# A change to a kernel

A Trainium2 kernel in raw Bass. Each change is traced through the code before it is run; then its result is given, and at the end why.

## The inputs

From the reference program:

~~~python
D_MODEL = 1024
BATCH = 1
SEQ = 256
DEPTH = 2
N_EVEN = (DEPTH + 1) // 2
N_ODD = DEPTH // 2
N_VRES = max(N_EVEN - 1, 0)
MIX_HALF = D_MODEL // 2
RW_WIDTH = MIX_HALF
RW_HEAD_DIM = 64
RW_HEADS = RW_WIDTH // RW_HEAD_DIM
RW_DECAY_RANK = 64
RW_ICLR_RANK = 64
RW_GATE_RANK = 128
RW_VRES_RANK = 32
RW_SHIFT_COLS = 3 * RW_WIDTH + RW_DECAY_RANK + RW_ICLR_RANK + RW_GATE_RANK
RW_SPLITS = (RW_WIDTH, 2 * RW_WIDTH, 3 * RW_WIDTH, 3 * RW_WIDTH + RW_DECAY_RANK,
             3 * RW_WIDTH + RW_DECAY_RANK + RW_ICLR_RANK)
RW_LN_EPS = 64e-5
POOL_WIDTH = MIX_HALF
POOL_WINDOWS = (2, 4, 8, 16)
POOL_GROUPS = len(POOL_WINDOWS)
POOL_GROUP_DIM = POOL_WIDTH // POOL_GROUPS
EVEN_IN = RW_SHIFT_COLS + POOL_WIDTH
EVEN_MIX = RW_WIDTH + POOL_WIDTH
DA_WIDTH = MIX_HALF
DA_HEAD_DIM = 64
DA_VALUE_DIM = 2 * DA_HEAD_DIM
DA_HEADS = DA_WIDTH // DA_VALUE_DIM
DA_QK_COLS = DA_HEADS * 2 * DA_HEAD_DIM
ROPE_THETA = 10000.0
Q_BLOCK = 128
SUBLN_EPS = 1e-5
S5_WIDTH = MIX_HALF
def setup_inputs(seed=0):
    out = dict(first_inputs(seed))
    for name, value in second_inputs(seed + 1).items():
        if name != "x":
            out[name + "_2"] = value
    return out
def setup_inputs(seed=0):
    import zlib
    import numpy as np
    out = dict(_drawn_inputs(seed))
    spreads = {}
    factors = {'rw_a0': 2.94,
     'rw_ln_g': 3.434,
     'rw_ln_b': 2.908,
     'da_q_norm': 4.146,
     'da_k_norm': 6.255,
     'da_lam_q1': 3.899,
     'da_lam_k1': 5.083,
     'da_subln': 4.423,
     's5_a_re': 64.0,
     's5_a_im': 24.928,
     's5_log_step': 23.016,
     's5_b_re': 25.064,
     's5_b_im': 30.112,
     's5_c_re': 25.528,
     's5_c_im': 28.512,
     'moe_b_group': 3.385,
     'moe_b_expert': 3.596,
     'conv_b_2': 3.132,
     'd_skip_2': 6.34,
     'ssd_norm_w_2': 4.168,
     'norm_ffn_w_2': 2.98,
     'final_norm_w_2': 8.259}
    for name, (base, spread) in spreads.items():
        noise = np.random.default_rng([zlib.crc32(name.encode()), seed]).standard_normal(out[name].shape)
        drawn = base * np.exp(spread * noise) if base else spread * noise
        out[name] = jnp.asarray(drawn.astype(out[name].dtype))
    for name, factor in factors.items():
        out[name] = (out[name] * factor).astype(out[name].dtype)
    return out
~~~

## The kernel

This version passes the check below. Parts that the changes do not touch are left out, as marked.

~~~python
import math
from contextlib import ExitStack, contextmanager
import numpy as np
import concourse.bass as bass
from concourse import mybir
from concourse.alu_op_type import AluOpType as ALU
F32 = mybir.dt.float32
F32R = mybir.dt.float32r
ACT = mybir.ActivationFunctionType
AX = mybir.AxisListType
MUL, ADD, SUB, MAX, MIN = ALU.mult, ALU.add, ALU.subtract, ALU.max, ALU.min
T = 256
NSLOT = 6
FEW = 3
SLOT = 4096
NE = 32
NA = 21640
STAGES = ["even", "moe0", "odd", "moe1", "hyb0", "ffn0", "hyb1", "ffn1", "fin"]
# ... lines 19 to 26 left out
CAP = 32
# ... lines 28 to 37 left out
    for st in stages:
# ... lines 39 to 43 left out
        if st in ("moe0", "moe1"):
# ... lines 45 to 54 left out
        if st in ("hyb0", "hyb1"):
# ... lines 56 to 65 left out
        if st in ("ffn0", "ffn1"):
# ... lines 67 to 74 left out
def tile_table(chunks):
    tiles, first = [], {}
# ... lines 77 to 79 left out
        first[name] = len(tiles)
# ... lines 81 to 94 left out
class Signal:
    def __init__(self, k, sem):
        self.k, self.sem, self.n, self.total = k, sem, 0, 0
    def up(self, *names):
        self.n += 1
        for name in names:
            self.k.at[name] = (self.sem, self.n)
        return self.sem, 1
    def now(self):
        return self.sem, self.n
class Banks:
    def __init__(self, ps, order):
        self.ps, self.order = ps, list(order)
        self.clear()
        self.of = {}
# ... lines 110 to 116 left out
        self.of[name] = b
# ... lines 118 to 137 left out
def bc(v, shape):
    return v.broadcast_to(list(shape))
def half2(p):
    return p.rearrange("p (a b) -> p a b", a=2)
class Kernel:
    def __init__(self, nc, ctx, Wd, Pd, x_in, out_d, stages):
        self.stages, self.Wd, self.Pd, self.x_in, self.out_d = stages, Wd, Pd, x_in, out_d
        def sb(name, n, t=F32):
            return ctx.enter_context(nc.sbuf_tensor(name, [128, n], t))
        def sem(name):
            return ctx.enter_context(nc.semaphore(name))
        self.X = sb("x", 2048)[:, :].rearrange("p (t d) -> p t d", t=2)
# ... lines 150 to 152 left out
        self.FLAG = ctx.enter_context(nc.sbuf_tensor("flag", [128, 2], mybir.dt.int32))
        with nc.sbuf_tensor("arena", [128, NA], F32) as arena:
# ... lines 155 to 158 left out
        with nc.sbuf_tensor("ring2", [128, (NSLOT - FEW) * SLOT + 2048], F32) as ring2:
# ... lines 160 to 167 left out
        self.banks, self.low, self.high = (Banks(self.ps, range(*r)) for r in ((0, 8), (0, 4), (4, 8)))
# ... lines 169 to 174 left out
        self.sig = {(st, e): Signal(self, sem(f"{st}_{e}")) for st in stages for e in ("pe", "dve", "act", "pool")}
# ... lines 176 to 178 left out
        for _, k, n in self.chunks:
# ... lines 180 to 186 left out
        first = split[0] if split else len(self.chunks)
        self.slot, self.freed, self.landing, self.place, held, turn = [], [], {}, {}, {}, 0
        order, aside = list(range(NSLOT)), self.aside(sem)
        for i, (name, k, n) in enumerate(self.chunks):
            if name in aside:
                area, landed, freed = aside[name]
                self.slot.append((landed, area[:, 0:k * n]))
                self.freed.append(freed)
                self.landing[name] = (landed, 16)
                continue
# ... lines 197 to 203 stand in the diff
            was, nth = held.get(s, (None, 0))
            self.freed.append(was and "free " + was)
            if name == "moe0_g0_3" or (s == 2 and was == "lora"):
                self.freed[-1] = "even mixed3"
            held[s] = (name, nth + 1)
            r, o = (ring, s) if s < FEW else (ring2, s - FEW)
            self.slot.append((self.s_slot[s], r[:, o * SLOT:o * SLOT + k * n]))
# ... lines 211 to 214 left out
        for l in range(2):
            ends = [i for i, c in enumerate(self.chunks) if c[0].startswith(f"moe{l}")]
# ... lines 217 to 221 left out
    def aside(self, sem):
        out = {}
        for st, before, done in (("moe0", "even", "even mixed3"), ("moe1", "odd", "odd z3")):
            if st in self.stages:
# ... lines 226 to 230 left out
                out[st + "_r"] = (r, sem(f"s_{st}_r"), done if st == "moe1" else None)
# ... lines 232 to 235 left out
        for banks in (self.banks, self.low, self.high):
            banks.clear()
        self.cut = {"a": 0, "v": 0}
    def keep(self, name, of):
        b = of.of[name]
        self.banks.of[name] = b
        for banks in (self.banks, self.low, self.high):
            if b in banks.order:
                banks.held[b] = name
    def after(self, name):
        if self.counting:
            return self.s_in, 1
        return self.at[name]
    def landed(self, name):
        return self.landing[name]
    def chunk(self, name):
        i = self.index[name]
        return self.slot[i][1].rearrange("p (k n) -> p k n", k=self.chunks[i][1])
    def source(self, i, n=None):
        _, k, m = self.chunks[i]
        return self.Wd[self.offs[i]:self.offs[i] + 128 * k * m].rearrange("(p n) -> p n", p=128)
    def consts(self, name):
        o, n, _ = self.coffs[name]
# ... lines 259 to 261 left out
    def par(self, name, i=0, n=1):
        at = PT[name][0]
        return self.PP[:, at + i:at + i + n]
    def stage_before(self, st):
        i = self.stages.index(st)
        return self.stages[i - 1] if i else None
    def stage_after(self, st):
        return (self.stages[self.stages.index(st) + 1:] + [None])[0]
    def ends(self, st):
        return [(s.sem, s.total) for (name, _), s in self.sig.items() if name == st and s.total]
class Area:
    def __init__(self, of, at=0, end=NA):
        self.of, self.at, self.end = of, at, end
# ... lines 275 to 285 left out
    before = K.stage_before(st)
# ... lines 287 to 295 left out
def bank(K, pe, name, of=None):
    p, was = (of or K.banks).take(name)
    if was is not None:
        pe.wait_ge(*K.after(was + " read"))
    return p
# ... lines 301 to 303 left out
C1, C2, C3 = 6.28125, 0.0019350051879882812, 3.0199159819568e-07
# ... lines 305 to 307 left out
    b, buf = Box(), Area(K.CS_T, 1408, 1946)
    (b.lr, b.st, b.rho, b.th, b.ph, b.kf, b.sn, b.cs, b.nr, b.ni, b.de, b.cr, b.ci, b.tp) = (buf(16) for _ in range(14))
    b.lm = buf(8)
    b.mx, b.sm, b.sl, b.sd = buf(16), buf(16), buf(1), buf(4)
    buf = Area(K.AR, s5_top() - 2048)
# ... lines 313 to 315 left out
def reduce2pi(v, S, dst, src, k):
    v.tensor_scalar(k, src, 1.0 / (2 * math.pi), MAGIC, MUL, ADD).then_inc(*S.up())
    v.wait_ge(*S.now())
    v.tensor_scalar(k, k, MAGIC, None, SUB).then_inc(*S.up())
    v.wait_ge(*S.now())
    less2pi(v, S, dst, src, k)
def less2pi(v, S, dst, src, k):
    v.scalar_tensor_tensor(out=dst, in0=k, scalar=-C1, in1=src, op0=MUL, op1=ADD).then_inc(*S.up())
    v.wait_ge(*S.now())
    v.scalar_tensor_tensor(out=dst, in0=k, scalar=-C2, in1=dst, op0=MUL, op1=ADD).then_inc(*S.up())
    v.wait_ge(*S.now())
    v.scalar_tensor_tensor(out=dst, in0=k, scalar=-C3, in1=dst, op0=MUL, op1=ADD).then_inc(*S.up())
    v.wait_ge(*S.now())
    v.tensor_scalar(dst, dst, 3.1415925, -3.1415925, MIN, MAX).then_inc(*S.up())
    v.wait_ge(*S.now())
def absolute(v, S, dst, src, name):
    v.scalar_tensor_tensor(out=dst, in0=src, scalar=-1.0, in1=src, op0=MUL, op1=MAX).then_inc(*S.up(name))
def sincos_act(K, a, S, sn, cs, r, mag, reduced, name):
    a.wait_ge(*K.after(reduced))
    a.activation(sn, r, ACT.Sin).then_inc(*S.up())
    a.activation(cs, mag, ACT.Sin, bias=K.par("hpi"), scale=-1.0).then_inc(*S.up(name))
def s5_pre_dve(K, v, st):
    S, b = K.sig[st, "dve"], s5_bufs(K)
    lm = b.lm
    def own():
        v.wait_ge(*S.now())
# ... lines 342 to 348 left out
    v.tensor_reduce(lm[:, 0:2], b.AG[:, 0:2, 0:64], AX.X, ADD).then_inc(*S.up("s5 lam"))
# ... lines 350 to 352 left out
    v.tensor_scalar(lm[:, 4:5], lm[:, 4:5], LAM_INIT, None, SUB).then_inc(*S.up())
    v.tensor_scalar(b.lr, K.par("s5_re", 0, 16), -1e-4, None, MIN).then_inc(*S.up())
# ... lines 355 to 369 left out
    v.tensor_scalar(b.nr, b.nr, 1.0, None, SUB).then_inc(*S.up())
# ... lines 371 to 390 left out
    for q in range(4):
# ... lines 392 to 398 left out
        v.tensor_scalar(b.KF, b.KF, MAGIC, None, SUB).then_inc(*S.up())
# ... lines 400 to 405 left out
def s5_pre_act(K, a, st):
    S, b = K.sig[st, "act"], s5_bufs(K)
# ... lines 408 to 410 left out
    a.activation(b.st, K.par("s5_ls", 0, 16), ACT.Exp).then_inc(*S.up("s5 step"))
# ... lines 412 to 421 left out
def norm_bufs(K, st):
    b, late = Box(), st[:3] in ("hyb", "ffn", "fin")
    area = Area(K.AR, NA - 2056 if late else 2048)
    b.ss, b.xn = area(8), area(2, 1024)
    b.end = area.at
    return b
def half_ready(K, e, st, t, n):
    before = K.stage_before(st)
    e.wait_ge(*(K.after(f"{before} X{t}{n}") if before else (K.s_in, 32)))
def after_moe(K, st):
    return (K.stage_before(st) or "moe")[:3] == "moe"
def squares_act(K, a, st, t, n):
    S, b = K.sig[st, "act"], norm_bufs(K, st)
    half_ready(K, a, st, t, n)
    cs, ss = slice(n * 512, (n + 1) * 512), [b.ss[:, i:i + 1] for i in (2 * t, 2 * t + 1, 4 + t)]
    a.activation(b.xn[:, t, cs], K.X[:, t, cs], ACT.Square, accum_out=ss[n]).then_inc(*S.up())
    a.wait_ge(*S.now())
    if n == 0:
        a.activation(ss[2], ss[0], ACT.Identity, bias=K.par("eps6"), scale=1.0 / 1024).then_inc(*S.up())
    else:
        a.activation(ss[2], ss[1], ACT.Sqrt, bias=ss[2], scale=1.0 / 1024).then_inc(*S.up(f"{st} root{t}"))
def root_ready_act(K, a, st):
    S = K.sig[st, "act"]
    if not K.stage_before(st):
        a.wait_ge(K.s_in, 32)
    a.activation(K.par("spare"), K.par("one"), ACT.Sqrt).then_inc(*S.up())
def scale_act(K, a, st, t):
    S, b = K.sig[st, "act"], norm_bufs(K, st)
    a.wait_ge(*K.after(f"{st} rstd{t}"))
    a.activation(b.xn[:, t, 512:1024], K.X[:, t, 512:1024], ACT.Copy, scale=b.ss[:, 6 + t:7 + t]).then_inc(
        *S.up(f"{st} xa{t}"))
def norm_act(K, a, st):
# ... lines 454 to 457 left out
    if after_moe(K, st):
        squares_act(K, a, st, 1, 1)
        scale_act(K, a, st, 0)
    else:
        scale_act(K, a, st, 0)
        squares_act(K, a, st, 1, 1)
    scale_act(K, a, st, 1)
def rstd_dve(K, v, st, t):
    S, b = K.sig[st, "dve"], norm_bufs(K, st)
    v.wait_ge(*K.after(f"{st} root{t}"))
    v.reciprocal(b.ss[:, 6 + t:7 + t], b.ss[:, 4 + t:5 + t]).then_inc(*S.up(f"{st} rstd{t}"))
def norm_half_dve(K, v, st, t):
    if st == "fin":
        fin_half_dve(K, v, st, t)
        return
    S, b = K.sig[st, "dve"], norm_bufs(K, st)
    rstd_dve(K, v, st, t)
# ... lines 475 to 482 stand in the diff
    norm_half_dve(K, v, st, 1)
def norm_pe(K, pe, st):
    S, b, ident = K.sig[st, "pe"], norm_bufs(K, st), K.par("ident", 0, 128)
    of, p = K.high if K.stage_before(st) == "odd" else K.banks, {}
    for t in range(2):
        for k in range(0, 8, 2):
            name = f"{st} nT{k}"
            if t == 0:
                p[k] = bank(K, pe, name, of)
                K.keep(name, of)
            if k == 0:
                pe.wait_ge(*K.after(f"{st} xv{t}"))
            elif k == 4:
                pe.wait_ge(*K.after(f"{st} xa{t}"))
            for kk in (k, k + 1):
                o = (kk - k) * 256 + t * 128
                r = pe.transpose(p[k][:, o:o + 128], b.xn[:, t, kk * 128:(kk + 1) * 128], ident)
            if t:
                r.then_inc(*S.up(name))
def norm_T_dve(K, v, st):
    S, g = K.sig[st, "dve"], "g_" + st
    norm_dve(K, v, st)
    for k in (0, 4):
        p = K.banks[f"{st} nT{k}"]
        v.wait_ge(*K.after(f"{st} nT{k}"))
        v.tensor_scalar(K.HT[:, k, :], p[:, 0:256], K.par(g, k), None, MUL).then_inc(*S.up())
        v.tensor_scalar(K.HT[:, k + 1, :], p[:, 256:512], K.par(g, k + 1), None, MUL).then_inc(
            *S.up(f"{st} nT{k} read"))
def norm_T_act(K, a, st):
    S, g = K.sig[st, "act"], "g_" + st
    norm_act(K, a, st)
    for k in (2, 6):
        p = K.banks[f"{st} nT{k}"]
        a.wait_ge(*K.after(f"{st} nT{k}"))
        a.activation(K.HT[:, k, :], p[:, 0:256], ACT.Copy, scale=K.par(g, k)).then_inc(*S.up())
        a.activation(K.HT[:, k + 1, :], p[:, 256:512], ACT.Copy, scale=K.par(g, k + 1)).then_inc(
            *S.up(f"{st} nT{k} read"))
def wait_features(K, pe, st, k):
    if k % 2 == 0:
        pe.wait_ge(*K.after(f"{st} nT{k} read"))
def moe_bufs(K, st):
# ... lines 524 to 533 stand in the diff
    b.SG = [buf(512) for _ in range(2)]
    b.HI = [buf(512) for _ in range(2)]
    b.HTr = [buf(4, 128) for _ in range(2)]
    b.SC = [buf(2, 128) for _ in range(2)]
    b.YS = [K.AR[:, i:i + 1024].rearrange("p (a b) -> p a b", a=2) for i in (0, 1024)]
# ... lines 539 to 585 stand in the diff
                for kk in range(2):
                    for j in range(4):
                        k = 2 * c + kk
                        r = pe.matmul(p[32 * j:32 * j + 32, :], xg[:, k, j * CAP:(j + 1) * CAP], w[:, kk * 4 + j, :],
                                      start=k == 0, stop=k == 7)
                r.then_inc(*S.up("free " + name, f"{st} {part}{q}"))
        p = bank(K, pe, f"{st} sT{q}")
        pe.wait_ge(*K.after(f"{st} weighed{q}"))
        for t in range(2):
            r = pe.transpose(p[:, t * 128:(t + 1) * 128], s[:, t, :], ident)
        r.then_inc(*S.up(f"{st} sT{q}"))
        p = bank(K, pe, f"{st} hT{q}")
        pe.wait_ge(*K.after(f"{st} u{q} read"))
        for k in range(4):
            r = pe.transpose(p[:, k * 128:(k + 1) * 128], b.HI[u][:, k * 128:(k + 1) * 128], ident)
# ... lines 601 to 606 stand in the diff
            name = f"{st}_d{q}_{k}"
            w = K.chunk(name)
            pe.wait_ge(*K.landed(name))
            for n in range(2):
                for j in range(4):
                    r = pe.matmul(ys[n][32 * j:32 * j + 32, :], b.HTr[u][:, k, j * CAP:(j + 1) * CAP],
                                  w[:, j, n * 512:(n + 1) * 512], start=k == 0, stop=k == 3)
            r.then_inc(*S.up("free " + name, f"{st} y{q}"))
        for t in range(2):
            for n in range(2):
                pe.wait_ge(*K.after(f"{st} y{q}{n} read"))
                p = bank(K, pe, f"{st} o{q}{n}{t}")
                pe.matmul(p, b.SC[u][:, t, :], b.YS[u][:, n, :], start=True, stop=True).then_inc(
                    *S.up(f"{st} o{q}{n}{t}"))
# ... lines 621 to 627 stand in the diff
    a.activation(b.p2, b.e2, ACT.Exp).then_inc(*S.up(st + " odds"))
    beside = s5_pre_act(K, a, st) if K.stage_after(st) == "odd" else iter(())
    for q in range(NE // 4):
        u = q % 2
        if q == NE // 4 - 1:
            flag = over_flag(K, a, st, l)
        a.wait_ge(*K.after(f"{st} g{q}"))
# ... lines 635 to 640 stand in the diff
        next(beside, None)
    over_act(K, a, st, l, flag)
def moe_dve(K, v, st):
# ... lines 644 to 702 stand in the diff
                        K.par("iota", 0, CAP).unsqueeze(1).unsqueeze(1).broadcast_to([128, 2, 4, CAP]),
                        ALU.is_equal).then_inc(*S.up(f"{st} onehot{q}"))
    def gathered(q):
        for k0 in (0, 4):
            v.wait_ge(*K.after(f"{st} x{q}{k0}"))
            v.tensor_tensor(b.XGs[q % 2][:, k0:k0 + 4, :],
                            K.banks[f"{st} x{q}{k0}"].rearrange("p (k n) -> p k n", k=4),
                            K.par("g_" + st, k0, 4).unsqueeze(2).broadcast_to([128, 4, 128]), MUL).then_inc(
                *S.up(f"{st} x{q}{k0} read"))
        own()
        v.tensor_tensor(b.SQs[q % 2], b.SQs[q % 2],
                        b.Gf[:, :, 4 * q:4 * q + 4].unsqueeze(3).broadcast_to([128, 2, 4, CAP]), MUL).then_inc(
# ... lines 715 to 717 left out
    v.tensor_reduce(b.gw, b.EX, AX.X, ADD).then_inc(*S.up())
    own()
    v.reciprocal(b.gw, b.gw).then_inc(*S.up())
    v.tensor_scalar(b.den, b.p2, 1.0, None, ADD).then_inc(*S.up())
    own()
    v.reciprocal(b.den, b.den).then_inc(*S.up())
    own()
    v.tensor_tensor(b.g1, b.gw, b.den, MUL).then_inc(*S.up())
# ... lines 726 to 746 stand in the diff
        if q == NE // 4 - 1:
            flag = over_flag(K, v, st, l)
        if q < NE // 4 - 1:
            own()
            one_hot(q + 1)
        v.wait_ge(*K.after(f"{st} u{q}"))
        v.wait_ge(*K.after(f"{st} g{q} read"))
# ... lines 754 to 780 left out
def over_flag(K, e, st, l):
    e.wait_ge(*K.after(st + " flag"))
    return e.value_load(K.FLAG[0:1, l:l + 1], min_val=0, max_val=1 << 20)
@contextmanager
def over_path(K, e, st, name, flag, hint=None):
# ... lines 786 to 795 left out
    dve, act, pe, _ = K.over[l]
# ... lines 797 to 800 left out
    b, (dve, act, done, dma), HT = over_bufs(K), K.over[l], K.HT
# ... lines 802 to 830 left out
def over_dve(K, v, st, l, flag):
    b, (done, act, pe, dma), G = over_bufs(K), K.over[l], kept_gates(K, l)
    with over_path(K, v, st, "dve", flag):
        for e in range(NE):
            v.wait_ge(act, e + 1)
            v.tensor_tensor(b.hi, K.ps[:, 4:8, 0:256], b.sg, MUL).then_inc(done, 1)
            for t in range(2):
                v.wait_ge(pe, 8 * e + 6 + 2 * t)
                v.scalar_tensor_tensor(out=K.X[:, t, :], in0=K.ps[:, 2 * t:2 * t + 2, :].rearrange("p n d -> p (n d)"),
                                       scalar=G[:, t, e:e + 1], in1=K.X[:, t, :], op0=MUL, op1=ADD).then_inc(done, 1)
        over_end(K, v, l)
def over_sp(K, sp, st, l):
    b, (dve, act, pe, dma) = over_bufs(K), K.over[l]
    first = K.index[st + "_g0_0"]
    with over_path(K, sp, st, "sp", over_flag(K, sp, st, l)):
        for e in range(NE):
# ... lines 847 to 849 left out
            for part, dst in ((0, b.wg), (4, b.wu), (8, b.wd)):
                for c in range(4):
                    o = K.offs[first + 12 * q + part + c]
                    src = K.Wd[o:o + 128 * SLOT].rearrange("(p k n) -> p k n", p=128, k=8 if part < 8 else 4)
                    if part < 8:
                        sp.dma_start(dst[:, 2 * c:2 * c + 2, :], src[:, j::4, :]).then_inc(dma, 16)
                    else:
                        sp.dma_start(dst[:, c, :], src[:, j, :]).then_inc(dma, 16)
# ... lines 858 to 863 left out
    b, cv, buf = Box(), K.consts("even_c"), Area(K.AR)
# ... lines 865 to 871 left out
    buf.at = base
# ... lines 873 to 908 left out
    h.G, h.G2T, h.GT, h.M1, h.M2, h.AT = h.H[0:6]
# ... lines 910 to 927 left out
def spread_heads(v, S, dst, src, mask, *names):
# ... lines 929 to 931 left out
    v.tensor_tensor(dst.rearrange("p c (h n) -> p c h n", h=2), s4, m4, MUL).then_inc(*S.up(*names))
def even_pe(K, pe, st):
    S, b = K.sig[st, "pe"], even_bufs(K)
# ... lines 935 to 937 left out
    def proj(i):
        pe.wait_ge(*K.landed(f"even_in{i}"))
        for j in range(0, 4 if i < 4 else 2, 2):
            for _ in proj_T_pe(K, pe, S, f"even_in{i}", j * 128, K.HT, 8, f"even u{i * 4 + j}", j == 2 or i == 4,
                               first=st if i == 3 and j == 0 else None):
# ... lines 943 to 954 left out
    pe.wait_ge(*K.landed("lora"))
# ... lines 956 to 979 left out
    def chunks(hp):
# ... lines 981 to 1002 left out
        for h, hf, nm in halves:
            p2 = bank(K, pe, nm + "C")
# ... lines 1005 to 1048 left out
        for h, hf, nm in halves:
            p, p2 = bank(K, pe, nm + "GX"), bank(K, pe, nm + "GT")
# ... lines 1051 to 1085 left out
        Vb, M2, AT, ST = (s.B[i] for i in (10, 4, 5, 13))
# ... lines 1087 to 1132 left out
def even_act(K, a, st):
    S, b = K.sig[st, "act"], even_bufs(K)
# ... lines 1135 to 1161 left out
    a.activation(b.TM2, b.TM2, ACT.Exp, scale=-0.5).then_inc(*S.up("even knorm"))
    proj(0)
    for g in (0, 2):
        a.wait_ge(*K.after(f"even p{g}"))
        for gg in range(2):
            a.activation(b.OT[:, 4 + g + gg, :], K.banks[f"even p{g}"][:, gg * 256:(gg + 1) * 256], ACT.Copy,
                         scale=K.par("pool_scale", g + gg)).then_inc(*S.up(f"even p{g} read"))
    proj(2)
    def chunks(hp):
# ... lines 1171 to 1177 left out
        a.activation(s.PV, s.PV, ACT.Exp, scale=-decay).then_inc(*S.up(f"even beside{hp}"))
        a.activation(s.PI, s.CU, ACT.Exp, scale=decay).then_inc(*S.up(f"even inverse{hp}"))
        a.activation(s.PT, s.CU, ACT.Exp, scale=-decay).then_inc(*S.up(f"even through{hp}"))
# ... lines 1181 to 1221 left out
        a.activation(b.RS[hp], K.banks[f"even var{hp}"][:, 0:256], ACT.Ln, bias=K.par("epsln"),
                     scale=1.0 / 64).then_inc(*S.up(f"even var{hp} read"))
# ... lines 1224 to 1228 left out
def even_dve(K, v, st):
    S, b = K.sig[st, "dve"], even_bufs(K)
    def own():
        v.wait_ge(*S.now())
    def tt(out, x, y, op, *names):
        v.tensor_tensor(out, x, y, op).then_inc(*S.up(*names))
    def spread(dst, src, mask, *names):
        spread_heads(v, S, dst, src, mask, *names)
    begin(K, v, st)
    norm_T_dve(K, v, st)
    def mix(f):
        M, U = b.M, b.U
# ... lines 1241 to 1249 left out
    src, dst = b.U[:, 14:18, :], W0
    v.wait_ge(*K.const_landed("even_c"))
    v.wait_ge(*K.after("even u16 read"))
    for lv in range(4):
# ... lines 1254 to 1258 left out
        src, dst = dst, (W1 if dst is W0 else W0)
# ... lines 1260 to 1292 left out
    def chunks(hp):
# ... lines 1294 to 1392 left out
        ST = s.B[13]
# ... lines 1394 to 1432 left out
    b.cosT, b.sinT, b.mask = cv[:, 0:256], cv[:, 256:512], cv[:, 512:768]
    b.RT, b.trow = cv[:, 768:896], cv[:, 896:1152]
    buf = Area(K.AR, 0, s5_top())
# ... lines 1436 to 1443 left out
    b.PR = []
# ... lines 1445 to 1454 left out
def proj_T_pe(K, pe, S, chunk, c0, rhs, n_k, name, freed, of=None, first=None):
# ... lines 1456 to 1474 left out
def odd_pe(K, pe, st):
    S, b = K.sig[st, "pe"], odd_bufs(K)
    ident, ones, ones64 = (K.par(n, 0, 128) for n in ("ident", "ones", "ones64"))
# ... lines 1478 to 1491 left out
        for part in range(2):
# ... lines 1493 to 1500 left out
        for i, (part, x) in enumerate(((0, b.TA), (1, b.TB), (1, b.Y[q % 2]), (0, b.Z[q % 2]))):
# ... lines 1502 to 1507 left out
        for _ in proj_T_pe(K, pe, S, f"odd_in{i}", j * 128, K.HT, 8, f"odd qk{i}{j}", j == 2, K.high):
# ... lines 1509 to 1516 left out
    def turn(i):
# ... lines 1518 to 1632 left out
def odd_act(K, a, st):
    S, b = K.sig[st, "act"], odd_bufs(K)
    def own():
        a.wait_ge(*S.now())
    if st not in K.stages[1:]:
        a.wait_ge(K.s_in, 32)
        for _ in s5_pre_act(K, a, st):
# ... lines 1640 to 1652 left out
    def rstd(i):
        for j in (0, 2):
# ... lines 1655 to 1657 left out
            a.activation(b.RS[:, j:j + 2, :], half2(K.high[f"odd qs{i}{j}"]), ACT.Ln, bias=K.par("eps6"),
                         scale=1.0 / 64).then_inc(*S.up(f"odd qs{i}{j} read"))
        own()
        a.activation(b.RS, b.RS, ACT.Exp, scale=-0.5).then_inc(*S.up(f"odd rs{i}"))
# ... lines 1662 to 1682 left out
    def head_rstd(j):
# ... lines 1684 to 1686 left out
        a.activation(b.RS[:, j:j + 2, :], half2(K.high[f"odd os{j}"]), ACT.Ln, bias=K.par("eps5"),
                     scale=1.0 / 128).then_inc(*S.up(f"odd os{j} read"))
# ... lines 1689 to 1710 left out
    a.activation(b.RS, b.RS, ACT.Tanh, scale=4 * GELU * 16 * 0.044715).then_inc(*S.up("odd tanh"))
# ... lines 1712 to 1733 left out
    S, b = K.sig[st, "dve"], odd_bufs(K)
    s = b.s
    def own():
        v.wait_ge(*S.now())
    def tt(out, x, y, op, *names):
        v.tensor_tensor(out, x, y, op).then_inc(*S.up(*names))
    if st not in K.stages[1:]:
        v.wait_ge(K.s_in, 32)
        for _ in s5_pre_dve(K, v, st):
# ... lines 1743 to 1886 left out
def split_tile(K, s):
    i, ks, cc, first, last = K.tiles[s]
# ... lines 1889 to 1893 left out
def cut_act(K, a, S, j):
    while K.cut["a"] <= j and K.cut["a"] < len(K.tiles):
        s = K.cut["a"]
        if K.tiles[s] is not None:
            name, w, hi, lo, first, last, double = split_tile(K, s)
# ... lines 1899 to 1904 left out
def cut_dve(K, v, S, j):
    while K.cut["v"] <= j and K.cut["v"] < len(K.tiles):
        s = K.cut["v"]
        if K.tiles[s] is not None:
            name, w, hi, lo, first, last, double = split_tile(K, s)
# ... lines 1910 to 1913 left out
def mm_cut(K, pe, S, out, j, name, first=None):
# ... lines 1915 to 1925 left out
def proj_pe(K, pe, S, j, name, fine=False, first=None):
    p = bank(K, pe, name)
    for n in range(2):
        for _ in mm_cut(K, pe, S, p[:, n * 256:(n + 1) * 256], j + n, name, None if n else first):
# ... lines 1930 to 1933 left out
def proj_beside(K, e, S, j, cut, todo=(), fine=False):
# ... lines 1935 to 1955 left out
    S, g = K.sig[st, "act"], "g_" + st
# ... lines 1957 to 1965 left out
        for kk in (k, k + 1):
# ... lines 1967 to 1970 left out
    S, g = K.sig[st, "dve"], "g_" + st
# ... lines 1972 to 1976 left out
        for kk in (k, k + 1):
# ... lines 1978 to 1985 left out
    b.cosT, b.sinT, b.tri = cv[:, 0:256], cv[:, 256:512], cv[:, 512:768]
# ... lines 1987 to 1992 left out
    buf = Area(K.AR)
    b.YH, b.YL = buf(16, 256, of=K.AR32), buf(16, 256, of=K.AR32)
    base = buf.at
    b.MG = buf(8, 256)
    buf.at = base
    r = b.ret = Box()
    r.T1, r.T2 = buf(2, 256), buf(2, 256)
# ... lines 2000 to 2006 left out
    buf.at = base
# ... lines 2008 to 2017 left out
    s.DT, s.CST, s.E1, s.E2 = (s.SQ[0:64, i, :] for i in range(4))
# ... lines 2019 to 2048 left out
def hyb_pe(K, pe, st):
    S, b = K.sig[st, "pe"], hyb_bufs(K, st)
    ones, ident = K.par("ones", 0, 128), K.par("ident", 0, 128)
# ... lines 2052 to 2063 left out
        for which in range(2):
# ... lines 2065 to 2149 left out
    def ssd_do(g):
        CV = s_.CVs[g % 2]
        def cum(hp):
# ... lines 2153 to 2200 left out
    for i in range(2):
        j = K.first_tile[f"{st}_wo{i}"]
        acc = [bank(K, pe, f"{st} wo{i}{t}") for t in range(2)]
        for kh in range(2):
# ... lines 2205 to 2208 left out
            for t in range(2):
                ts = slice(t * 128, (t + 1) * 128)
                for k in range(4):
                    kk = 4 * kh + k
# ... lines 2213 to 2217 left out
def hyb_act(K, a, st):
    S, b = K.sig[st, "act"], hyb_bufs(K, st)
    def own():
        a.wait_ge(*S.now())
# ... lines 2222 to 2227 left out
        for _ in range(later):
# ... lines 2229 to 2233 left out
        a.activation(o.RS, o.RS, ACT.Exp, scale=-0.5).then_inc(*S.up(f"{st} rs{name}"))
# ... lines 2235 to 2241 left out
        for which in range(2):
# ... lines 2243 to 2277 left out
    def gates(gn, dst):
        for i in range(2):
            c = K.first_tile[f"{st}_{gn}{i}"]
            for j in (0, 2):
                yield from proj_beside(K, a, S, c + j, cut_act)
                a.wait_ge(*K.after(f"{st} {gn}{i}{j}"))
                a.activation(dst[:, i * 4 + j:i * 4 + j + 2, :], half2(K.banks[f"{st} {gn}{i}{j}"]), ACT.Tanh,
                             scale=0.5).then_inc(*S.up(f"{st} {gn}{i}{j} read"))
# ... lines 2286 to 2302 left out
        a.activation(s_.E1, s_.E1, ACT.Exp, scale=-1.0).then_inc(*S.up())
        a.activation(s_.AE, b.alog, ACT.Exp).then_inc(*S.up())
        own()
        a.activation(s_.E1, s_.E1, ACT.Ln, bias=K.par("one")[0:64, :]).then_inc(*S.up(st + " dt log"))
# ... lines 2307 to 2342 left out
    def ssd_do(g):
        def cum(hp):
            se, p = s_.SE[hp % 2], K.banks[f"{st} cum{g}{hp}"]
            a.wait_ge(*K.after(f"{st} cum{g}{hp}"))
            for i in range(2):
                hh = 8 * g + 2 * hp + i
                a.activation(se[:, i, 0:256], p[:, i * 256:(i + 1) * 256], ACT.Relu, bias=s_.CS[:, 0, hh:hh + 1],
                             scale=-1.0).then_inc(*S.up())
                a.activation(se[:, i, 256:384], p[:, i * 256 + 128:(i + 1) * 256], ACT.Relu, bias=s_.CS[:, 1, hh:hh + 1],
                             scale=-1.0).then_inc(*S.up(f"{st} cum{g}{hp} read"))
# ... lines 2353 to 2378 left out
    S, b = K.sig[st, "dve"], hyb_bufs(K, st)
    def own():
        v.wait_ge(*S.now())
# ... lines 2382 to 2396 left out
        for which, dst, sc in ((0, r_.QRs[h % 2], 1.0), (1, r_.KRs[h % 2], 1.0 / 16)):
# ... lines 2398 to 2490 left out
        v.tensor_tensor(s_.EACH, K.par("ident", 0, 128)[0:64, 0:32], K.par("ident", 0, 128)[0:64, 32:64], ADD).then_inc(
            *S.up())
# ... lines 2493 to 2594 left out
    b, buf = Box(), Area(K.AR)
# ... lines 2596 to 2598 left out
def ffn_pe(K, pe, st):
    S, b = K.sig[st, "pe"], ffn_bufs(K)
# ... lines 2601 to 2603 left out
        for j, part in ((0, "g"), (2, "u")):
# ... lines 2605 to 2607 left out
    for i in range(11):
# ... lines 2609 to 2613 left out
        for t in range(2):
            ts = slice(t * 128, (t + 1) * 128)
            for n in range(2):
                o, cc = acc[t, n], slice(n * 512, (n + 1) * 512)
                for k in range(2):
                    kk = 2 * i + k
# ... lines 2620 to 2626 left out
    S, b = K.sig[st, "act"], ffn_bufs(K)
# ... lines 2628 to 2630 left out
        for _ in proj_beside(K, a, S, c, cut_act):
# ... lines 2632 to 2638 left out
        for _ in proj_beside(K, a, S, c + 2, cut_act):
# ... lines 2640 to 2648 left out
    S, b = K.sig[st, "dve"], ffn_bufs(K)
# ... lines 2650 to 2673 left out
def sp_program(K, sp):
    sp.dma_start(K.PP[:, :], K.Pd).then_inc(K.s_in, 16)
    sp.dma_start(K.X, K.x_in.rearrange("(t p) d -> p t d", p=128)).then_inc(K.s_in, 16)
    for i, (name, k, n) in enumerate(K.chunks):
# ... lines 2678 to 2681 left out
        landed, dst = K.slot[i]
# ... lines 2683 to 2698 left out
    S, b = K.sig[st, "dve"], norm_bufs(K, st)
# ... lines 2700 to 2713 left out
    for st in K.stages:
# ... lines 2715 to 2725 left out
    for st in K.stages:
# ... lines 2727 to 2739 left out
    for st in K.stages:
# ... lines 2741 to 2752 left out
def pool_program(K, g):
    if K.stages[0] + "_c" in K.coffs:
        load_consts(K, g, K.stages[0])
    for st in K.stages:
        nxt = K.stage_after(st)
# ... lines 2758 to 2764 left out
    o, n, _ = K.coffs[st + "_c"]
# ... lines 2766 to 2768 left out
        K = Kernel(nc, ctx, Wd, Pd, x_in, out_d, stages)
        for p in (pe_program, dve_program, act_program, pool_program, sp_program):
            p(K, Count())
        K.counting = False
# ... lines 2773 to 2862 left out
        for r, part in enumerate(("re", "im")):
# ... lines 2864 to 2923 left out
def pack_params(inp):
    o = np.zeros((128, NP), np.float32)
    def put(name, v):
        at, n = PT[name]
        o[:, at:at + n] = v
    for l in range(2):
# ... lines 2930 to 2932 left out
        put(f"g_ffn{l}", cols(inp["norm_ffn_w_2"][l]))
        put(f"rb{l}", brow(np.concatenate([inp["moe_b_group"][l], inp["moe_b_expert"][l]])))
    for name, key in (("mu", "rw_mu"), ("w0", "rw_w0"), ("a0", "rw_a0"), ("k_k", "rw_k_k"), ("k_a", "rw_k_a"),
                      ("r_k", "rw_r_k"), ("ln_g", "rw_ln_g"), ("ln_b", "rw_ln_b"), ("pool_scale", "pool_scale"),
                      ("s5_d", "s5_d"), ("subln", "da_subln")):
        put(name, cols(inp[key][0].reshape(-1)))
    put("qn", cols(np.concatenate([inp["da_q_norm"][0]] * 2)))
    put("kn", cols(np.concatenate([inp["da_k_norm"][0]] * 2)))
    for name, key in (("s5_re", "s5_a_re"), ("s5_im", "s5_a_im"), ("s5_ls", "s5_log_step")):
        put(name, cols(inp[key][0].reshape(-1)))
    put("eps6", 1e-6)
    put("eps5", 1e-5)
    put("epsln", 64e-5)
    put("one", 1.0)
    put("hpi", math.pi / 2)
    put("ident", np.eye(128))
# ... lines 2949 to 2955 stand in the diff
def pack(inputs, stages):
    table = chunk_table(stages) + [(name, 1, n) for name, n in const_table(stages)]
    W = np.empty((sum(128 * k * n for _, k, n in table),), np.float32)
    at = 0
    for name, k, n in table:
        size = 128 * k * n
        W[at:at + size].reshape(128, k, n)[...] = pack_chunk(name, inputs).reshape(128, k, n)
        at += size
    return W, pack_params(inputs)
def kernel(**inputs):
# ... lines 2966 to 2970 left out
    W, P = pack(inputs, STAGES)
# ... lines 2972 to 2978 left out
~~~

## The check

Each version is built for the chip and then run in the instruction-level simulator with its race detector on. The run must end, and the outputs must be finite and agree with the reference within bounds. A version can fail by a data race, a semaphore race, a deadlock, NaN or inf, wrong values, a read of memory that it has not written, or a refusal by the build. The simulator fills memory that was never written with NaN and refuses most reads of bytes that still belong to an earlier tile. The race detector takes semaphore waits and drains, with what follows from them, as order. Queue order serves between TensorE's matmuls and transposes, except in the row-tile case below; on another engine it does not order a compute instruction's write after an earlier compute instruction's read, whatever the distance. It also counts as data races, when nothing orders them, two engines on one PSUM bank and 32-partition quadrant, reads included; two matmuls from different row tiles of one tiling mode into one bank and quadrant; and two Pool instructions in which different Q7 cores both read or both write the same 16 partitions, the cores being counted from each operand's start partition. A wait on an engine's compute instruction covers its earlier compute instructions. Most reads of SBUF or PSUM bytes last written under another tensor's name are refused, padding included.

## Change 1, to the kernel above

~~~diff
--- before.py
+++ after.py
@@ -197,7 +197,7 @@
             if name == "moe0_g0_0":
                 order, turn = [3, 4, 5, 2, 0, 1], 0
             elif name == f"moe1_g{NE // 4 - 1}_0":
-                order, turn = [0, 1, 2, 4, 5, 3], 0
+                order, turn = [1, 3, 4, 2, 0, 5, 1, 2, 0, 4, 5, 3], 0
             elif i == first:
                 order, turn = list(range(FEW)), 0
             s, turn = order[turn % len(order)], turn + 1
@@ -475,8 +475,11 @@
     v.wait_ge(*S.now())
     v.tensor_scalar(b.xn[:, t, 0:512], K.X[:, t, 0:512], b.ss[:, 6 + t:7 + t], None, MUL).then_inc(*S.up(f"{st} xv{t}"))
 def next_half_dve(K, v, st):
-    if K.stage_after(st):
-        norm_half_dve(K, v, K.stage_after(st), 0)
+    nxt = K.stage_after(st)
+    if nxt:
+        if nxt[:3] == "moe":
+            scale_router_dve(K, v, nxt)
+        norm_half_dve(K, v, nxt, 0)
 def norm_dve(K, v, st):
     if after_moe(K, st):
         norm_half_dve(K, v, st, 0)
@@ -524,10 +527,11 @@
     b = norm_bufs(K, st)
     buf = Area(K.AR, b.end, s5_top())
     b.L = buf(2, 36)
-    b.EX, b.MG, b.CM = buf(2, 4), buf(2, 4), buf(2, 4)
-    b.PR = buf(2, 4, 8)
-    b.EL, b.M1, b.M2, b.C8, b.W8 = (buf(2, 8) for _ in range(5))
-    b.gm, b.gw, b.e1, b.e2, b.p2, b.den, b.g1, b.g2 = (buf(2, 1) for _ in range(8))
+    b.EX, b.G4, b.CG, b.MG, b.E1, b.E2, b.DD = (buf(2, 4) for _ in range(7))
+    b.A1, b.C1, b.M1, b.L2, b.A2, b.C2, b.M2, b.W = (buf(2, 32) for _ in range(8))
+    b.gm, b.gw, b.e2, b.p2, b.den, b.g1, b.g2 = (buf(2, 1) for _ in range(7))
+    b.tot = buf(1)
+    b.seg8, b.seg4 = buf(8, 8), buf(2, 4)
     b.Gf, b.Sf, b.POS, b.GO = (buf(2, 32) for _ in range(4))
     b.SQs = [buf(2, 4, CAP) for _ in range(2)]
     b.XGs = [buf(8, 4 * CAP) for _ in range(2)]
@@ -539,47 +543,111 @@
     return b
 def kept_gates(K, l):
     return K.GS[:, l * 64:(l + 1) * 64].rearrange("p (t e) -> p t e", t=2)
+def scale_router_dve(K, v, st):
+    c = K.chunk(st + "_r")
+    v.wait_ge(*K.landed(st + "_r"))
+    v.tensor_tensor(c, c, K.par("g_" + st, 0, 8).unsqueeze(2).broadcast_to([128, 8, 36]), MUL).then_inc(
+        *K.sig[st, "dve"].up(st + " router"))
+def turn_pe(K, pe, st):
+    S, ident = K.sig[st, "pe"], K.par("ident", 0, 128)
+    of = K.high if K.stage_before(st) == "odd" else K.banks
+    for t in range(2):
+        for n in range(2):
+            name = f"{st} T{t}{n}"
+            p = bank(K, pe, name, of)
+            K.keep(name, of)
+            half_ready(K, pe, st, t, n)
+            for k in range(4):
+                r = pe.transpose(p[:, k * 128:(k + 1) * 128], K.X[:, t, (4 * n + k) * 128:(4 * n + k + 1) * 128], ident)
+            r.then_inc(*S.up(name))
+def turned(K, st, t, n):
+    return K.HT[:, 4 * n:4 * n + 4, t * 128:(t + 1) * 128], K.banks[f"{st} T{t}{n}"].rearrange("p (k n) -> p k n", k=4)
+def turn_dve(K, v, st):
+    S = K.sig[st, "dve"]
+    if after_moe(K, st):
+        scale_router_dve(K, v, st)
+        norm_half_dve(K, v, st, 0)
+    for n in range(2):
+        dst, src = turned(K, st, 0, n)
+        v.wait_ge(*K.after(f"{st} T0{n}"))
+        v.tensor_copy(dst, src).then_inc(*S.up(f"{st} T0{n} read"))
+    norm_half_dve(K, v, st, 1)
+def turn_act(K, a, st):
+    S = K.sig[st, "act"]
+    root_ready_act(K, a, st)
+    squares_act(K, a, st, 0, 0)
+    squares_act(K, a, st, 0, 1)
+    squares_act(K, a, st, 1, 0)
+    scale_act(K, a, st, 0)
+    squares_act(K, a, st, 1, 1)
+    for n in range(2):
+        dst, src = turned(K, st, 1, n)
+        a.wait_ge(*K.after(f"{st} T1{n}"))
+        a.activation(dst, src, ACT.Copy).then_inc(*S.up(f"{st} T1{n} read"))
+    scale_act(K, a, st, 1)
+def features_pe(K, pe, st):
+    S, b, ident = K.sig[st, "pe"], norm_bufs(K, st), K.par("ident", 0, 128)
+    for k in range(0, 8, 2):
+        p = bank(K, pe, f"{st} nT{k}")
+        for kk in (k, k + 1):
+            for t in range(2):
+                o = (kk - k) * 256 + t * 128
+                r = pe.transpose(p[:, o:o + 128], b.xn[:, t, kk * 128:(kk + 1) * 128], ident)
+        r.then_inc(*S.up(f"{st} nT{k}"))
+def features_act(K, a, st):
+    S, g = K.sig[st, "act"], "g_" + st
+    for k in range(0, 8, 2):
+        p = K.banks[f"{st} nT{k}"]
+        a.wait_ge(*K.after(f"{st} nT{k}"))
+        for kk, names in ((k, []), (k + 1, [f"{st} nT{k} read"])):
+            o = (kk - k) * 256
+            a.activation(K.HT[:, kk, :], p[:, o:o + 256], ACT.Copy, scale=K.par(g, kk)).then_inc(*S.up(*names))
 def moe_pe(K, pe, st):
     S, b, l = K.sig[st, "pe"], moe_bufs(K, st), int(st[-1])
     ident, ones, tri = (K.par(n, 0, 128) for n in ("ident", "ones", "tri"))
-    norm_pe(K, pe, st)
+    turn_pe(K, pe, st)
     c = K.chunk(st + "_r")
-    pe.wait_ge(*K.landed(st + "_r"))
+    pe.wait_ge(*K.after(st + " router"))
     for t in range(2):
         p = bank(K, pe, f"{st} r{t}")
         for k in range(8):
-            if t == 0:
-                wait_features(K, pe, st, k)
+            if k % 4 == 0:
+                pe.wait_ge(*K.after(f"{st} T{t}{k // 4} read"))
             r = pe.matmul(p[:, 0:36], K.HT[:, k, t * 128:(t + 1) * 128], c[:, k, :], start=k == 0, stop=k == 7)
         r.then_inc(*S.up(f"{st} r{t}", f"free {st}_r"))
     p = bank(K, pe, st + " pos")
     pe.wait_ge(*K.after(st + " chosen"))
     pe.matmul(p[:, 0:32], tri, b.Sf[:, 0, :], start=True, stop=True)
     pe.matmul(p[:, 32:64], ones, b.Sf[:, 0, :], start=True, stop=False)
-    pe.matmul(p[:, 32:64], tri, b.Sf[:, 1, :], start=False, stop=True)
-    pe.matmul(p[:, 64:96], ones, b.Sf[:, 0, :], start=True, stop=False)
-    pe.matmul(p[:, 64:96], ones, b.Sf[:, 1, :], start=False, stop=True).then_inc(*S.up(st + " pos"))
+    pe.matmul(p[:, 32:64], tri, b.Sf[:, 1, :], start=False, stop=True).then_inc(*S.up(st + " pos"))
     def gather(q):
         s = b.SQs[q % 2].rearrange("p t e c -> p t (e c)")
         for k0 in (0, 4):
             p = bank(K, pe, f"{st} x{q}{k0}")
             if k0 == 0:
                 pe.wait_ge(*K.after(f"{st} onehot{q}"))
+            if q == 0:
+                for t in range(2):
+                    pe.wait_ge(*K.after(f"{st} x{'va'[k0 // 4]}{t}"))
             for k in range(4):
                 for t in range(2):
                     r = pe.matmul(p[:, k * 128:(k + 1) * 128], b.xn[:, t, (k0 + k) * 128:(k0 + k + 1) * 128],
                                   s[:, t, :], start=t == 0, stop=t == 1)
             r.then_inc(*S.up(f"{st} x{q}{k0}"))
     gather(0)
+    p = bank(K, pe, st + " tot")
+    pe.matmul(p[:, 0:32], ones, b.Sf[:, 0, :], start=True, stop=False)
+    pe.matmul(p[:, 0:32], ones, b.Sf[:, 1, :], start=False, stop=True).then_inc(*S.up(st + " tot"))
     for q in range(NE // 4):
         u = q % 2
         if q == NE // 4 - 1:
             flag, hint = over_flag(K, pe, st, l), pe.mark_branch_hint_location()
         s, xg = b.SQs[u].rearrange("p t e c -> p t (e c)"), b.XGs[u]
-        pe.wait_ge(*K.after(f"{st} x{q}4 read"))
         for part in "gu":
             p = bank(K, pe, f"{st} {part}{q}")
             for c in range(4):
+                if part == "g" and c % 2 == 0:
+                    pe.wait_ge(*K.after(f"{st} x{q}{2 * c} read"))
                 name = f"{st}_{part}{q}_{c}"
                 w = K.chunk(name)
                 pe.wait_ge(*K.landed(name))
@@ -601,6 +669,8 @@
         r.then_inc(*S.up(f"{st} hT{q}"))
         if q < NE // 4 - 1:
             gather(q + 1)
+        if q == 1:
+            features_pe(K, pe, st)
         ys = [bank(K, pe, f"{st} y{q}{n}") for n in range(2)]
         pe.wait_ge(*K.after(f"{st} hT{q} read"))
         for k in range(4):
@@ -621,7 +691,7 @@
     over_pe(K, pe, st, l, flag, hint)
 def moe_act(K, a, st):
     S, b, l = K.sig[st, "act"], moe_bufs(K, st), int(st[-1])
-    norm_T_act(K, a, st)
+    turn_act(K, a, st)
     a.wait_ge(*K.after(st + " groups"))
     a.activation(b.EX, b.EX, ACT.Exp).then_inc(*S.up())
     a.wait_ge(*K.after(st + " second"))
@@ -635,6 +705,8 @@
         a.activation(b.SG[u], K.banks[f"{st} g{q}"], ACT.Silu).then_inc(*S.up(f"{st} g{q} read"))
         a.wait_ge(*K.after(f"{st} sT{q}"))
         a.activation(b.SC[u], half2(K.banks[f"{st} sT{q}"][:, 0:256]), ACT.Copy).then_inc(*S.up(f"{st} sT{q} read"))
+        if q == 1:
+            features_act(K, a, st)
         next(beside, None)
         a.wait_ge(*K.after(f"{st} y{q}"))
         a.activation(b.YS[u][:, 0, :], K.banks[f"{st} y{q}0"], ACT.Copy).then_inc(*S.up(f"{st} y{q}0 read"))
@@ -644,59 +716,78 @@
     S, b, l = K.sig[st, "dve"], moe_bufs(K, st), int(st[-1])
     def own():
         v.wait_ge(*S.now())
-    norm_T_dve(K, v, st)
+    turn_dve(K, v, st)
+    v.memset(b.seg8, 1.0).then_inc(*S.up())
+    v.memset(b.seg4, 1.0).then_inc(*S.up())
+    own()
+    v.memset(b.seg8[:, :, 0:1], 0.0).then_inc(*S.up())
+    v.memset(b.seg4[:, :, 0:1], 0.0).then_inc(*S.up())
     for t in range(2):
         v.wait_ge(*K.after(f"{st} r{t}"))
-        v.tensor_tensor(b.L[:, t, :], K.banks[f"{st} r{t}"][:, 0:36], K.par(f"rb{l}", 0, 36), ADD).then_inc(
-            *S.up(f"{st} r{t} read"))
-    own()
-    def first(mask, cum, n):
-        for t in range(2):
-            v.tensor_tensor_scan(cum[:, t, :], mask[:, t, :], mask[:, t, :], 0.0, MAX, MAX).then_inc(*S.up())
-        own()
-        v.tensor_copy(mask[:, :, 0:1], cum[:, :, 0:1]).then_inc(*S.up())
-        v.tensor_tensor(mask[:, :, 1:n], cum[:, :, 1:n], cum[:, :, 0:n - 1], SUB).then_inc(*S.up())
-        own()
-    def spread(dst, w, *names):
-        d = dst.rearrange("p t (g j) -> p t g j", g=4)
-        for t in range(2):
-            v.tensor_tensor(d[:, t], b.MG[:, t, :].unsqueeze(2).broadcast_to([128, 4, 8]),
-                            w[:, t, :].unsqueeze(1).broadcast_to([128, 4, 8]), MUL).then_inc(*S.up(*names))
-    v.tensor_reduce(b.gm, b.L[:, :, 0:4], AX.X, MAX).then_inc(*S.up())
-    own()
-    v.tensor_tensor(b.EX, b.L[:, :, 0:4], bc(b.gm, [128, 2, 4]), SUB).then_inc(*S.up())
-    own()
-    v.tensor_scalar(b.MG, b.EX, 0.0, None, ALU.is_ge).then_inc(*S.up(st + " groups"))
-    own()
-    first(b.MG, b.CM, 4)
-    v.tensor_tensor(b.PR, b.L[:, :, 4:36].rearrange("p t (g j) -> p t g j", g=4),
-                    b.MG.unsqueeze(3).broadcast_to([128, 2, 4, 8]), MUL).then_inc(*S.up())
-    own()
-    v.tensor_reduce(b.EL, b.PR.rearrange("p t g j -> p t j g"), AX.X, ADD).then_inc(*S.up())
-    own()
-    v.tensor_reduce(b.e1, b.EL, AX.X, MAX).then_inc(*S.up())
-    own()
-    v.tensor_tensor(b.EL, b.EL, bc(b.e1, [128, 2, 8]), SUB).then_inc(*S.up())
-    own()
-    v.tensor_scalar(b.M1, b.EL, 0.0, None, ALU.is_ge).then_inc(*S.up())
-    own()
-    first(b.M1, b.C8, 8)
-    v.scalar_tensor_tensor(out=b.EL, in0=b.M1, scalar=-1e30, in1=b.EL, op0=MUL, op1=ADD).then_inc(*S.up())
-    own()
-    v.tensor_reduce(b.e2, b.EL, AX.X, MAX).then_inc(*S.up(st + " second"))
-    own()
-    v.tensor_tensor(b.M2, b.EL, bc(b.e2, [128, 2, 8]), ALU.is_ge).then_inc(*S.up())
-    own()
-    first(b.M2, b.C8, 8)
-    v.tensor_tensor(b.W8, b.M1, b.M2, ADD).then_inc(*S.up())
-    own()
-    spread(b.Sf, b.W8, st + " chosen")
-    own()
+        if t == 0:
+            own()
+        v.scalar_tensor_tensor(out=b.L[:, t, :], in0=K.banks[f"{st} r{t}"][:, 0:36], scalar=norm_bufs(K, st).ss[:, 6 + t:7 + t],
+                               in1=K.par(f"rb{l}", 0, 36), op0=MUL, op1=ADD).then_inc(*S.up(f"{st} r{t} read"))
+    def by_group(x):
+        return x.rearrange("p t (g j) -> p t g j", g=4)
+    def flat(x):
+        return x.rearrange("p t e -> p (t e)")
+    def each(x):
+        return x.unsqueeze(3).broadcast_to([128, 2, 4, 8])
+    L4, L8 = b.L[:, :, 0:4], by_group(b.L[:, :, 4:36])
+    A1, M1, L2, A2, M2 = (by_group(x) for x in (b.A1, b.M1, b.L2, b.A2, b.M2))
+    own()
+    v.tensor_reduce(b.E1, L8, AX.X, MAX).then_inc(*S.up())
+    top1 = S.now()
+    v.tensor_reduce(b.gm, L4, AX.X, MAX).then_inc(*S.up())
+    topg = S.now()
+    v.wait_ge(*top1)
+    v.tensor_tensor(A1, L8, each(b.E1), ALU.is_ge).then_inc(*S.up())
+    mask1 = S.now()
+    v.wait_ge(*topg)
+    v.tensor_tensor(b.G4, L4, bc(b.gm, [128, 2, 4]), ALU.is_ge).then_inc(*S.up())
+    maskg = S.now()
+    v.wait_ge(*mask1)
+    v.tensor_tensor_scan(flat(b.C1), flat(b.seg8.rearrange("p (t g) j -> p t (g j)", t=2)), flat(b.A1), 0.0, MUL, ADD).then_inc(*S.up())
+    count1 = S.now()
+    v.wait_ge(*maskg)
+    v.tensor_tensor_scan(flat(b.CG), flat(b.seg4), flat(b.G4), 0.0, MUL, ADD).then_inc(*S.up())
+    countg = S.now()
+    v.wait_ge(*count1)
+    v.scalar_tensor_tensor(out=b.M1, in0=b.C1, scalar=1.0, in1=b.A1, op0=ALU.is_equal, op1=MUL).then_inc(*S.up())
+    first1 = S.now()
+    v.wait_ge(*countg)
+    v.scalar_tensor_tensor(out=b.MG, in0=b.CG, scalar=1.0, in1=b.G4, op0=ALU.is_equal, op1=MUL).then_inc(*S.up())
+    firstg = S.now()
+    v.wait_ge(*first1)
+    v.scalar_tensor_tensor(out=L2, in0=M1, scalar=-1e30, in1=L8, op0=MUL, op1=ADD).then_inc(*S.up())
+    rest = S.now()
+    v.tensor_tensor(b.EX, L4, bc(b.gm, [128, 2, 4]), SUB).then_inc(*S.up(st + " groups"))
+    v.wait_ge(*rest)
+    v.tensor_reduce(b.E2, L2, AX.X, MAX).then_inc(*S.up())
+    top2 = S.now()
+    v.wait_ge(*firstg)
+    v.tensor_tensor(M1, M1, each(b.MG), MUL).then_inc(*S.up())
+    v.wait_ge(*top2)
+    v.tensor_tensor(A2, L2, each(b.E2), ALU.is_ge).then_inc(*S.up())
+    mask2 = S.now()
+    v.tensor_tensor(b.DD, b.E2, b.E1, SUB).then_inc(*S.up())
+    apart = S.now()
+    v.wait_ge(*mask2)
+    v.tensor_tensor_scan(flat(b.C2), flat(b.seg8.rearrange("p (t g) j -> p t (g j)", t=2)), flat(b.A2), 0.0, MUL, ADD).then_inc(*S.up())
+    count2 = S.now()
+    v.tensor_tensor(by_group(b.W), A2, each(b.MG), MUL).then_inc(*S.up())
+    in_group = S.now()
+    v.wait_ge(*apart)
+    v.tensor_tensor(b.DD, b.DD, b.MG, MUL).then_inc(*S.up())
+    v.wait_ge(*in_group)
+    v.scalar_tensor_tensor(out=b.M2, in0=b.C2, scalar=1.0, in1=b.W, op0=ALU.is_equal, op1=MUL).then_inc(*S.up())
+    own()
+    v.tensor_tensor(b.Sf, b.M1, b.M2, ADD).then_inc(*S.up(st + " chosen"))
+    v.tensor_reduce(b.e2, b.DD, AX.X, ADD).then_inc(*S.up(st + " second"))
     pos = K.banks[st + " pos"]
     v.wait_ge(*K.after(st + " pos"))
-    v.tensor_tensor(b.POS, half2(pos[:, 0:64]), b.Sf, MUL).then_inc(*S.up())
-    own()
-    v.tensor_scalar(b.POS, b.POS, 1.0, None, SUB).then_inc(*S.up())
+    v.tensor_tensor(b.POS, half2(pos[:, 0:64]), b.Sf, MUL).then_inc(*S.up(st + " pos read"))
     own()
     def one_hot(q):
         v.tensor_tensor(b.SQs[q % 2], b.POS[:, :, 4 * q:4 * q + 4].unsqueeze(3).broadcast_to([128, 2, 4, CAP]),
@@ -726,21 +817,20 @@
     own()
     v.tensor_tensor(b.g2, b.g1, b.p2, MUL).then_inc(*S.up())
     own()
-    v.tensor_tensor(b.M1, b.M1, bc(b.g1, [128, 2, 8]), MUL).then_inc(*S.up())
-    v.tensor_tensor(b.M2, b.M2, bc(b.g2, [128, 2, 8]), MUL).then_inc(*S.up())
-    own()
-    v.tensor_tensor(b.W8, b.M1, b.M2, ADD).then_inc(*S.up())
-    own()
-    spread(b.Gf, b.W8)
-    v.tensor_reduce(b.e1[:, 0, :], pos[:, 64:96], AX.X, MAX).then_inc(*S.up(st + " pos read"))
-    own()
-    v.tensor_scalar(b.e1[:, 0, :], b.e1[:, 0, :], float(CAP), 0.0, SUB, MAX).then_inc(*S.up())
-    own()
-    v.tensor_copy(K.FLAG[:, l:l + 1], b.e1[:, 0, :]).then_inc(*S.up(st + " flag"))
-    v.tensor_scalar(b.GO, b.POS, CAP - 0.5, None, ALU.is_ge).then_inc(*S.up())
+    v.tensor_tensor(b.M1, b.M1, bc(b.g1, [128, 2, 32]), MUL).then_inc(*S.up())
+    v.tensor_tensor(b.M2, b.M2, bc(b.g2, [128, 2, 32]), MUL).then_inc(*S.up())
+    own()
+    v.tensor_tensor(b.Gf, b.M1, b.M2, ADD).then_inc(*S.up())
+    v.tensor_scalar(b.GO, b.POS, CAP + 0.5, None, ALU.is_ge).then_inc(*S.up())
     own()
     v.tensor_tensor(kept_gates(K, l), b.GO, b.Gf, MUL).then_inc(*S.up())
     gathered(0)
+    v.wait_ge(*K.after(st + " tot"))
+    v.tensor_reduce(b.tot, K.banks[st + " tot"][:, 0:32], AX.X, MAX).then_inc(*S.up(st + " tot read"))
+    own()
+    v.tensor_scalar(b.tot, b.tot, float(CAP), 0.0, SUB, MAX).then_inc(*S.up())
+    own()
+    v.tensor_copy(K.FLAG[:, l:l + 1], b.tot).then_inc(*S.up(st + " flag"))
     beside = s5_pre_dve(K, v, st) if K.stage_after(st) == "odd" else iter(())
     for q in range(NE // 4):
         u = q % 2
@@ -2949,7 +3039,7 @@
     put("ones", 1.0)
     r = np.arange(128)
     put("tri", r[:, None] <= r[None, :])
-    put("iota", np.arange(32))
+    put("iota", np.arange(1, 33))
     r = np.arange(128) // 64
     put("ones64", r[:, None] == r[None, :])
     return o
~~~

### Trace

1. Hunks in order.
 - Slot order from `moe1_g7_0` becomes a 12-long list.
 - `next_half_dve` adds `scale_router_dve` for a moe successor.
 - `moe_bufs` replaces small tensors with 32-wide ones and adds `tot`, `seg8`, `seg4`.
 - New `turn_*` and `features_*` functions: T banks, nT banks, HT.
 - `moe_pe`: router from raw X, waits on `router`, `T.. read`, `xv`/`xa`; a `tot` bank; a split wait on `x{q}0 read` and `x{q}4 read`; `features_pe` at q=1.
 - `moe_act`: `turn_act`, and `features_act` at q=1.
 - `moe_dve`: routing rewritten with selective waits, POS one-based, flag moved after `gathered(0)`.
 - `iota` becomes 1..32.

2. Slots. g7_0..3 take 1,3,4,2; u7_0..3 take 0,5,1,2; d7_0..3 take 0,4,5,3. Each DMA waits for `free` of the earlier occupant. u7_2 waits on g7_0, u7_3 on g7_3, d7_0 on u7_0, d7_1 on g7_2, d7_2 on u7_1, d7_3 on g7_1. PE consumes g, then u, then d, so every awaited chunk is older in consumption order and no cycle forms. The set {0..5} is again fully used by the last six chunks, with 4,5,3 last as before. Lines 211 to 214 and 217 to 221 are left out, so placement for the over path is not judged.

3. Router scaling. Who orders the in-place multiply? `v.wait_ge(*K.landed(st + "_r"))` precedes it, and PE now waits `router` instead of landing, which implies landing. Each moe stage scales once: `after_moe` is false behind even and odd, so only `next_half_dve` runs it there. `moe1_r` is DMAed after `odd z3`. Could DVE wait for it before giving z3? The odd z values feed the output that makes X, and `next_half_dve` needs X; the exact call line is left out.

4. Turn. PE takes T00, T01, T10, T11 and waits `half_ready` for each X half, then transposes fp32 X with ident into a 512-column bank. DVE copies T0n to HT columns 0:128, ACT copies T1n to 128:256. Earlier PE readers of HT precede the T transposes, and the wait on T covers them. Router t=0 waits T00 read at k=0 and T01 read at k=4; t=1 likewise on ACT. ACT needs rstd0 before T1n; DVE gives that before its T0n waits. No cycle. All four T names are kept, the same number as the four nT names before.

5. Scaling mathematics. X times (g·w), then `scalar=...ss[:, 6 + t:7 + t]`, plus bias, equals the former logit up to fp32 rounding. That reciprocal is completed by the `v.wait_ge(*S.now())` inside the norm half. The operation has one PSUM input and a `[P,1]` scalar in SBUF; the Trainium skill's PSUM page allows at most one PSUM tensor input and does not count pointer scalars.

6. Memsets on `seg8` touch the arena before any r wait. Do readers of the previous stage still use it? DVE has waited T01 (PE after its previous stage) and root1 (ACT after its own), and its own wait after rstd1 covers DVE's earlier reads. `own()` separates the full memset from the column memset, and the `own()` at t=0 covers the latter. The pool program's arena use is not fully printed.

7. Routing, each wait by hand. E1 and gm follow `own()`. A1 waits top1, G4 waits topg, C1 waits mask1, CG waits maskg. M1 waits count1, MG waits countg, L2 waits first1, E2 waits rest. M1*MG overwrites M1: its reader L2 is finished by the wait on `rest`, and MG by `firstg`. A2 waits top2; DD reads E2 and E1, both complete. C2 waits mask2, and W reads A2 and MG. DD*MG waits apart. M2 waits in_group, whose number is above count2, so C2 is covered. `own()` precedes Sf and e2. No missing edge.

8. Do values match? The scan computes seg·state + A: with seg8 zero at j=0 the count restarts in each of 8 groups over 64 elements, and seg4 restarts at each t over 8. Count equal to 1 times the mask gives the first maximum. Second choice: L2 has -1e30 only at the first maximum. DD summed over the one-hot MG is E2-E1 of the chosen group, which is what p2 exponentiates. EX is unchanged.

9. One-based positions. `tri` includes the diagonal, so a chosen token has POS 1 and up, an unchosen one 0; iota is 1..32, so 0 matches nothing. Overflow was POS>=31.5 zero-based, and now is >=32.5 one-based: the same tokens. The gates multiply 32-wide M1, M2; M1's reader Sf is behind several waits.

10. pos and tot. pos is read once and signals `pos read`. tot has its own bank, start then accumulate, and reads Sf already guarded by `chosen`. DVE reduces it to `[128,1]`, with `own()` between each step, before the FLAG copy and `flag`. PE issues tot right after gather(0), while DVE reaches its wait after `gathered(0)`: no cycle.

11. gather(0) waits xv0, xv1 and then xa0, xa1; all are signalled by norm halves and `scale_act`. Weights: c=0,1 use k 0..3 after `x{q}0 read`; c=2,3 use k 4..7 after `x{q}4 read`. Correct split.

12. q=1: PE order is g1,u1,sT1,hT1,x20,x24,nT0,nT2,nT4,nT6,y10,y11,o100... If banks rotate by eight, nT0 and nT2 follow o010 and o011, nT4 follows g1, nT6 follows u1, y10 follows sT1, y11 follows hT1. Then o100 and o101 follow x20 and x24 reads. Would DVE read x2 only after o1? That would hang, but `gathered(2)` in the loop sits in lines 754 to 780, left out, and `take` is left out too. PE produces x2 before y1, so reading it earlier is the natural order. ACT drains g1 and sT1 before the features and y1 afterwards, so its side agrees.

13. HT rewritten at q=1: ACT waits nT after the router matmuls finished on PE; DVE's copy was awaited by PE. xn is still alive since gather uses it to q=7. PE awaits `y10 read`, behind the features on ACT, long before the over path.

14. Space. The small buffers grow from 256 to 727 words, 1884 bytes. The printed moe allocations then reach 11231 words; `s5_top()` is not printed, but NA is 21640, so growth is small.

15. Nothing found fails on printed lines. The riskiest new access is the PSUM bank shift at q=1, where nT4 follows `g1 read`, which ACT signals before its features; the in-place M1 product is closed by `v.wait_ge(*rest)`. Residual doubt lies in the hidden DVE order of x2 against o1, and in hidden slot placement. The forecast is a pass.

Verdict before the run: it passes the check (chance of passing: 80 in 100).

### Result

The version passed the check. It also gave the right result on a Trainium2 chip.

## Why change 1 passed

A near version failed with a data race:

~~~text
RaceCondition: Single-core race (core 0)
READ(arena) without proper synchronization with prior op WRITE(arena) which is Activation instruction #164, but this READ is only synchronized with Activation instructions through #163.
Prior Instruction I-26154 : ACT Activation wait:S[moe0_dve]>=6 out=[dt.float32@arena_set+3592:[[21640, 128], [1, 512]]] in=[dt.float32@x_set+1536:[[2048, 128], [1, 512]], 0, dt.float32@arena_set+2055:[[21640, 128], [1, 1]], 0] func=ActivationFunctionType.Copy  update:S[moe0_act]++1
[cut]
~~~

From that version to this one:

~~~diff
--- before.py
+++ after.py
@@ -627,4 +627,7 @@
             if k0 == 0:
                 pe.wait_ge(*K.after(f"{st} onehot{q}"))
+            if q == 0:
+                for t in range(2):
+                    pe.wait_ge(*K.after(f"{st} x{'va'[k0 // 4]}{t}"))
             for k in range(4):
                 for t in range(2):
~~~

The easiest place to break is the first gather. Before the change, `norm_pe` transposed `b.xn` ahead of everything in the moe stage, and its waits on `xv{t}` and `xa{t}` ordered later PE reads too. Now `turn_pe` transposes `K.X`, so those waits are gone, and `gather(0)` is PE's first reader of `b.xn`.

The wait on `onehot0` covers earlier DVE work, so the `xv` halves are safe. It does not cover ACT's last `scale_act(K, a, st, 1)`: that comes after the `T11` copy, whose `read` signal is the last one the router needs. The new `pe.wait_ge(*K.after(f"{st} x{'va'[k0 // 4]}{t}"))` closes this.

The near version lacks it. Its message names a Copy written at arena 3592. `xn` starts at 2056, and 2056 + 1024 + 512 = 3592, so this is `b.xn[:, 1, 512:1024]`, scaled by `ss[7]` at 2055. The reader is ordered only through Activation #163, which fits the `T11` copy just before #164. The message does not name the reader; it is likely the `k0 = 4` matmul of `gather(0)`. The deciding rule, in the message and the check, is that a wait covers the signalled instruction and earlier ones, not the next.

The trace in hindsight. The forecast was right, and step 11 decided it: `xa1` is awaited before the first matmul that reads that half. It did not say that `onehot0` leaves exactly this write uncovered, and step 15 ranked a PSUM bank shift as riskier.

Step 12 is false in two places under its own rotation by eight. "nT0 and nT2 follow o010 and o011": the predecessors are `o001` and `o011`, since `t` is the outer loop. "o100 and o101 follow x20 and x24 reads": the second is `o110`. The conclusion about early `x2` reads does not change.

Steps 2, 3, 6, 12 and 14 leaned on left-out lines (slot placement, the odd call site, Pool's arena use, `take`, `gathered` in the loop, `s5_top()`). The pass settles that none of them fails this check.

To carry over. When a change removes a stage that was the first reader of a buffer on one engine, list the waits that went with it and check that the next reader there awaits each producer's last write, since a wait on the signal just before that write does not cover it.
